# A change to a kernel

A Trainium2 kernel in raw Bass. Each change is traced through the code before it is run; then its result is given, and at the end why.

## The inputs

From the reference program:

~~~python
D_MODEL = 1024
BATCH = 1
SEQ = 512
DEPTH = 1
DEC_BATCH = 8
DEC_SEQ = 8
PAST_LEN = 256
PAGE_SIZE = 128
SSM_WIDTH = D_MODEL // 2
SSM_GROUP = 16
N_SSM_GROUPS = SSM_WIDTH // SSM_GROUP
SSM_STATE = 64
DT_MIN = 1e-3
DT_MAX = 1e-1
HEAD_DIM = 64
N_Q_HEADS = (D_MODEL // 2) // HEAD_DIM
N_KV_HEADS = 2
GQA = N_Q_HEADS // N_KV_HEADS
CMP_LEN = 32
CMP_STRIDE = 16
SLC_BLOCK = 64
TOP_N = 8
WINDOW = 512
Q_BLOCK = 128
NEG_INF = -1e30
FORCE_BONUS = 1e4
Q_W = N_Q_HEADS * HEAD_DIM
KV_W = 2 * N_KV_HEADS * HEAD_DIM
NSA_GATE_W = 3 * N_Q_HEADS
D_IN_PROJ = SSM_WIDTH + Q_W + 3 * KV_W + NSA_GATE_W + 2 * D_MODEL
N_EXPERT_GROUPS = 4
EXPERTS_PER_GROUP = 4
N_EXPERTS = N_EXPERT_GROUPS * EXPERTS_PER_GROUP
TOP_K_INNER = 2
D_FF_EXPERT = 256
MOE_CHUNK = 2048
PLE_DIM = 256
RMS_EPS = 1e-6
kernel_name = "hybrid_s5_nsa_hmoe_decode_step"
~~~

The reference program's inputs, by name, type and shape:

~~~text
x_prompt: float32 [1, 512, 1024]
x_sample: float32 [8, 8, 1024]
p_prompt: float32 [1, 1, 512, 256]
p_sample: float32 [1, 8, 8, 256]
cache_cmp_kv: float32 [1, 20, 128, 2, 2, 64]
cache_slc_kv: float32 [1, 20, 128, 2, 2, 64]
cache_win_kv: float32 [1, 8, 256, 2, 2, 64]
state_ssm: float32 [1, 8, 32, 64, 2]
page_table: int32 [8, 2]
norm1_g: float32 [1, 1024]
w_in: float32 [1, 1024, 3864]
ssm_lam_re: float32 [1, 32, 64]
ssm_lam_im: float32 [1, 32, 64]
ssm_log_dt: float32 [1, 32]
ssm_b_re: float32 [1, 32, 64, 16]
ssm_b_im: float32 [1, 32, 64, 16]
ssm_c_re: float32 [1, 32, 16, 64]
ssm_c_im: float32 [1, 32, 16, 64]
ssm_d: float32 [1, 512]
w_glu: float32 [1, 512, 512]
b_glu: float32 [1, 512]
cmp_pe: float32 [1, 2, 32, 64]
cmp_w1: float32 [1, 2, 32, 64, 64]
cmp_w2: float32 [1, 2, 64, 64]
w_ssm_out: float32 [1, 512, 1024]
w_nsa_out: float32 [1, 512, 1024]
w_o: float32 [1, 1024, 1024]
norm2_g: float32 [1, 1024]
w_route_group: float32 [1, 1024, 4]
b_route_group: float32 [1, 4]
w_route_expert: float32 [1, 1024, 16]
b_route_expert: float32 [1, 16]
w_exp_gate: float32 [1, 16, 1024, 256]
w_exp_up: float32 [1, 16, 1024, 256]
w_exp_down: float32 [1, 16, 256, 1024]
w_ple: float32 [1, 256, 1024]
w_ple_gate: float32 [1, 1024, 1024]
final_norm_g: float32 [1024]
~~~

## The kernel

This version passes the check below. Parts that the changes do not touch are left out, as marked.

~~~python
from contextlib import ExitStack
import math
import numpy as np
import concourse.bass as bass
from concourse import mybir
F32 = mybir.dt.float32
BF16 = mybir.dt.bfloat16
I32 = mybir.dt.int32
ALU = mybir.AluOpType
ACT = mybir.ActivationFunctionType
X = mybir.AxisListType.X
P = 128
D = 1024
KD = D // P
NP_, NSEQ, NDEC = 512, 8, 8
ROWS = NP_ + NSEQ * NDEC
# ... lines 17 to 19 left out
PAST = 256
# ... lines 21 to 25 left out
HD, NH, NKV, GQA = 64, 8, 2, 4
KVW = 256
COL_Q, COL_KV, COL_GA, COL_GB = 512, 1024, 1816, 2840
NKVG = 3 * KVW + 3 * NH
SCALE = HD ** -0.5
NEG = -1e30
CL, CS = 32, 16
CT0 = CL
CTOK = CT0 + NP_ + NSEQ * PAST
NBLK = CTOK // CS - 1
CJ_P = CT0 // CS
CJ_S = CJ_P + NP_ // CS
SJ = PAST // CS
# ... lines 39 to 41 left out
MAXR = -(-ROWS // CAP)
# ... lines 43 to 45 left out
class Plan:
    def __init__(self):
        self.at, self.by, self.count, self.order = {}, {}, {}, []
    def add(self, key, engine):
        self.at[key] = len(self.order)
        self.order.append(key)
# ... lines 52 to 55 left out
def attention_items():
    items = []
    for t in range(NSEQ // 2):
        items += [("sc", t, 0, 0), ("s", t, 1, 0), ("s", t, 2, 0)]
    return items
ITEMS = attention_items()
GROUPS = []
for _i, _it in enumerate(ITEMS):
    if GROUPS and (ITEMS[GROUPS[-1][-1]][:3] == _it[:3]):
        GROUPS[-1].append(_i)
# ... lines 66 to 95 stand in the diff
    b, r, half = UNITS[u]
    return list(range(b + 1)) + (["c"] if r == 1 else [])
COMPRESS = {0: [("pre", 0, 1), ("pre", 0, 2)], 1: [("pre", 0, 3), ("gelu", 0, 0)],
            2: [("pre", 1, 0), ("kc", 0, 0), ("pre", 1, 1), ("cs", 0, 0), ("pre", 1, 2)], 3: [("pre", 1, 3), ("gelu", 1, 0)],
            4: [("vcp", 0, 0), ("vcs", 0, 0)]}
CACHED_AT = {6: 0, 7: 2, 8: 4, 9: 6}
def prompt_steps():
    steps, waiting, turned = [("pre", 0, 0)], [], []
    def value(v, c):
        if v == "cached":
            return
        steps.append(("v", v, c))
        if UNITS[v][1:] == (1, 1) and c == "c":
            steps.append(("o", UNITS[v][0], 0))
    def turn_some(last):
        steps.extend(("t", v, c) for v, c in waiting)
# ... lines 112 to 115 left out
    for i in range(len(UNITS) + U_LAG):
        if i < len(UNITS):
            steps.append(("s", i, 0))
            steps.append(("e", i, 0))
        rest = [("e", i, 1)] if i < len(UNITS) else []
        if i in COMPRESS:
            steps += rest + COMPRESS[i]
            rest = []
        if i % 4 == 2 and 2 < i < len(UNITS):
            rest.append(("cs", i // 4, 0))
# ... lines 126 to 128 left out
        for turn in turns:
            waiting.append(turn)
# ... lines 131 to 170 left out
def second_norm_steps():
    steps = [("xT", 0, 0), ("wo", 0, 1), ("xT", 1, 0), ("wo", 1, 1), ("xT", 0, 1), ("xT", 2, 0), ("wo", 4, 1)]
# ... lines 173 to 177 left out
def embedding_steps():
    left = [("product",) + job for job in PP_JOBS[len(PP_JOBS) - PP_LEFT:] + [(NT - 1, 0)]]
    steps = left[0:1] + [("turn", 0, 0)] + left[1:]
# ... lines 181 to 187 left out
def entry_steps():
    steps = [("turn", 0), ("u", 0), ("turn", 1)]
# ... lines 190 to 192 left out
def make_plan():
# ... lines 194 to 257 left out
        elif what in ("rt", "rb"):
# ... lines 259 to 265 left out
    for what, t, c in embedding_steps():
        if what == "turn":
            for k in range(2):
                p.add(("x2T", t, k), "act")
        elif what == "product":
# ... lines 271 to 275 left out
WEIGHTS = [("u", ("u", NT - 1)), ("kv0", ("kv", NT - 1)), ("kv1", ("kv", NT - 1)), ("g0", ("gb", 1, 1)),
           ("g1", ("gb", 3, 1)), ("q", ("q", 3, 1)), ("g2", ("gb", 5, 1)), ("g3", ("gb", 7, 1)), ("glu", ("glu", 3, 1)),
           ("w1k0", None), ("w1k1", None),
           ("so", ("ab", KD - 1, 1)), ("no", ("bb", KD - 1, 1)), ("wo0", ("wo", NT - 1, 1)), ("wo1", ("wo", NT - 2, 1)),
# ... lines 280 to 282 left out
def build(nc, I, O):
    (y_prompt, y_sample, o_cmp_p, o_slc_p, o_win_p, o_ssm_p, o_cmp_s, o_slc_s, o_win_s, o_ssm_s) = O
    u_dram = nc.dram_tensor("u_rows", (ROWS, SSM_W), F32).ap()
    g_dram = nc.dram_tensor("gate_rows", (NSEQ * NDEC, 3 * NH), F32).ap()
    tg_dram = nc.dram_tensor("gates_by_features", (KD, P, 2, ROWS), F32).ap()
    k_dram = nc.dram_tensor("kernel_taps", (GRP, NG, P), F32).ap()
    h2_dram = nc.dram_tensor("h2_rows", (ROWS, D), F32).ap()
# ... lines 290 to 293 left out
    with ExitStack() as ctx:
        def sem(name):
            return ctx.enter_context(nc.semaphore(name))
        def sb(name, shape, dt=F32, stack=ctx):
            return stack.enter_context(nc.sbuf_tensor(name, shape, dt))
        def flat(t):
            return (t if isinstance(t, bass.AP) else t[:]).rearrange("p a b -> p (a b)")
        ps = ctx.enter_context(nc.psum_tensor("ps", [P, 8, 512], F32))
# ... lines 302 to 308 stand in the diff
        ones_b = sb("ones_b", [P, P], BF16)
        msk_b = sb("msk_b", [P, NT, NE], BF16)
        ebase = sb("ebase", [P, NE])
# ... lines 312 to 314 left out
        ptab = sb("ptab", [1, 2 * NSEQ], I32)
        ring = [sb(f"w_slot{i}", [P, 4096]) for i in range(NW)]
        hT = sb("hT", [P, KD, ROWS])
        gates = flat(hT).rearrange("p (m w n) -> p m w n", m=4, w=2)
        kv = sb("kv", [P, NT, NKVG])
        tgate = sb("tgate", [P, NT, 3 * NH])
        tgate_s = sb("tgate_s", [P, 4, 3])
        qg_t = sb("qg", [P, 2 * 4 * ROWS])
        qT = qg_t[:, 0:4 * ROWS].rearrange("p (g n) -> p g n", g=GQA)
        gluT = qg_t[:, 4 * ROWS:].rearrange("p (k n) -> p k n", k=4)
# ... lines 325 to 327 left out
        with ExitStack() as s5:
# ... lines 329 to 333 left out
            zgT = vt[:].rearrange("p a b -> p (a b)")[:, 0:4 * ROWS].rearrange("p (k n) -> p k n", k=4)
# ... lines 335 to 338 left out
            stage_b = flat(gluT).rearrange("p (b w n) -> p b w n", b=4, w=2)
            xg = xg_t[:, 0:NG * NCH].rearrange("p (g n) -> p g n", g=NG)
            hst = sb("hst", [P, 2, NS, NCH], stack=s5)
            fin = sb("fin", [P, 2, 1 + NSEQ, NS], stack=s5)
# ... lines 343 to 362 left out
        with ExitStack() as late:
            onsaT = sb("onsaT", [P, 4, ROWS], stack=late)
            ab_out = [(flat(qT) if m < 4 else flat(kv))[:, ROWS * (m % 4):ROWS * (m % 4 + 1)] for m in range(KD)]
            with ExitStack() as at:
                caches = sb("caches", [P, 2, NSEQ, 2, KVW], stack=at)
                kvct_t = sb("kvct", [P, 2 * CTOK], stack=at)
                kvct = kvct_t[:].rearrange("p (k i g) -> p k i g", k=2, i=CS)
                kts = kvct_t[:, 0:2 * NSEQ * PAST].rearrange("p (r s n) -> p r s n", r=2, s=NSEQ)
                pe_r = flat(hT)[0:2 * CL, 4096:4096 + 2 * HD].rearrange("p (u d) -> p u d", u=2)
                w2 = flat(hT)[:, 4224:4224 + 2 * P].rearrange("p (k e) -> p k e", k=2)
                rawc = flat(hT)[:, 0:NSEQ * 2 * KVW].rearrange("p (s u n) -> p s u n", s=NSEQ, u=2)
                cx = sb("cx", [P, 2, 2, NBLK], stack=at)
                cc = sb("cc", [P, 2], stack=at)
                kc = sb("kc", [P, NBLK], stack=at)
                kcbd = sb("kcbd", [P, NKV, 32], stack=at)
# ... lines 378 to 388 stand in the diff
                w_p = sb("w_p", [P, len(UNITS), 2, 2], stack=at)
# ... lines 390 to 407 stand in the diff
                mt = sb("mt", [P, 2, HALF], stack=fin_s)
                hn = sb("hn", [P, 2, D], stack=fin_s)
                w_rt = sb("w_rt", [P, KD, 32], stack=fin_s)
# ... lines 411 to 416 left out
                wdn = flat(merged)[:, 0:4 * D].rearrange("p (u k n) -> p u k n", u=2, k=2)
# ... lines 418 to 425 left out
                lgT = flat(actT[:, 0])[:, 0:2 * P].rearrange("p (u n) -> p u n", u=2)
# ... lines 427 to 435 left out
                base = sb("base", [P, 2, NT], stack=fin_s)
# ... lines 437 to 443 left out
                ysb = flat(onsaT)[:, 0:2 * D].rearrange("p (u n) -> p u n", u=2)
                hg = flat(hT)[:, 0:2 * D].rearrange("p (u n) -> p u n", u=2)
                row_at = flat(hT)[:, 4 * D:4 * D + 2 * P].rearrange("p (u n) -> p u n", u=2)
                row_atT = flat(hT)[:, 4 * D + 2 * P:4 * D + 4 * P].rearrange("p (u n) -> p u n", u=2)
                hgT = flat(hT)[:, 2 * D:4 * D].rearrange("p (u k n) -> p u k n", u=2, k=KD)
                yg = wgu[:].rearrange("p u w k n -> p (u w k n)")[:, 0:4 * D].rearrange("p (u c n) -> p u c n", u=2, c=2)
                p_in = flat(kv)[:, 0:NT * PLE].rearrange("p (t n) -> p t n", t=NT)
                pT = flat(kv)[:, NT * PLE:NT * PLE + 2 * ROWS].rearrange("p (k n) -> p k n", k=2)
                gf = flat(kv)[:, NT * PLE + 2 * ROWS:NT * PLE + 2 * ROWS + D]
                pps = [qg_t[:, 1024 + D * t:1024 + D * t + D] for t in range(3)] + [hn[:, 1], hn[:, 0]]
                tpg = flat(qT)[:, 0:1024].rearrange("p (u n) -> p u n", u=2)
# ... lines 455 to 467 left out
        glu_made, fin_out, outs = sem("glu_made"), sem("states_written"), sem("outputs_written")
        gates_made, gd_out, gs_ld = sem("gates_made"), sem("gates_written"), sem("sample_gates_loaded")
        pt_ld = sem("page_table_loaded")
# ... lines 471 to 484 stand in the diff
        gu_ld, wd_ld = ([sem(f"{w}_weights_loaded{u}") for u in range(2)] for w in ("gate_up", "down"))
        h2_out = [sem(f"h2_written{u}") for u in range(2)]
        msk_made, pos_made, rounds_made = sem("choices_made"), sem("slots_made"), sem("rounds_made")
# ... lines 488 to 509 left out
        w_parts = {"g%d" % i: 2 for i in range(KD // 2)} | {"q": KD * NKV, "w1k0": NKV, "w1k1": NKV, "no": NKV}
# ... lines 511 to 516 left out
        def wk(name, n, at=0, k=KD):
# ... lines 518 to 522 left out
        def _(sp):
            xp = I["x_prompt"][0].rearrange("(t p) d -> p t d", p=P)
            xs = I["x_sample"].rearrange("s q d -> (s q) d")
            def rows(src, t, dst):
                a = src[0][:, t, :] if t < 4 else src[1]
                return sp.dma_start(dst[0:TILES[t], t, :], a)
            def load_weights(name):
# ... lines 530 to 566 left out
                elif name == "no":
                    for h in range(NKV):
                        sp.dma_start(wk("no", D, 0, 4)[HD * h:HD * h + HD],
                                     I["w_nsa_out"][0].rearrange("(h m d) n -> h d m n", h=NKV, m=GQA)[h]).then_inc(s, 16)
# ... lines 571 to 574 left out
            rows((xp, xs), 0, x_in).then_inc(x_ld[0], 16)
            load_weights("u")
            for t in range(1, NT):
                rows((xp, xs), t, x_in).then_inc(x_ld[t], 16)
# ... lines 579 to 586 left out
            sp.wait_ge(*emptied(("kv", NT - 1)))
            for n, (op, os) in enumerate(((o_cmp_p, o_cmp_s), (o_slc_p, o_slc_s), (o_win_p, None))):
                sp.dma_start(op[0, 0].rearrange("(t p) a h d -> p t (a h d)", p=P),
                             kv[:, 0:4, KVW * n:KVW * n + KVW]).then_inc(outs, 16)
                if os is not None:
                    sp.dma_start(os[0].rearrange("s q a h d -> (s q) (a h d)"),
                                 kv[0:64, 4, KVW * n:KVW * n + KVW]).then_inc(outs, 16)
            for s in range(NSEQ):
                sp.dma_start(o_win_s[0, s, PAST:PAST + NDEC].rearrange("q a h d -> q (a h d)"),
                             kv[NDEC * s:NDEC * s + NDEC, 4, 2 * KVW:3 * KVW]).then_inc(outs, 16)
# ... lines 597 to 607 left out
            for a in range(2):
                for k in range(NKV):
                    for g in range(GQA):
                        row = 64 * a + 32 * k + NDEC * g
                        sp.dma_start(tgate_s[row:row + NDEC], gv[a, k, g]).then_inc(gs_ld, 16)
# ... lines 613 to 665 left out
            sp.wait_ge(pe_done, PLAN.done(("o", len(GROUPS) - 1)))
            sp.wait_ge(*emptied(("o", len(GROUPS) - 1)))
            for t in range(NT):
                rows((xp, xs), t, x).then_inc(x_res, 16)
            sp.dma_start(w_rt[:, :, 0:4], I["w_route_group"][0].rearrange("(k p) n -> p k n", p=P)).then_inc(rt_ld, 16)
            sp.dma_start(w_rt[:, :, 4:20], I["w_route_expert"][0].rearrange("(k p) n -> p k n", p=P)).then_inc(rt_ld, 16)
            sp.dma_start(b_rt[:, 0:4], I["b_route_group"].broadcast_to([P, 4])).then_inc(rt_ld, 16)
            sp.dma_start(b_rt[:, 4:20], I["b_route_expert"].broadcast_to([P, 16])).then_inc(rt_ld, 16)
# ... lines 674 to 688 left out
            sp.dma_start(gf, I["final_norm_g"].rearrange("(o n) -> o n", o=1).broadcast_to([P, D])).then_inc(gf_ld, 16)
# ... lines 690 to 727 left out
        def _(pool):
            count = [0]
            def link(ins):
                count[0] += 1
                ins.then_inc(pool_step, 1)
                pool.wait_ge(pool_step, count[0])
            link(pool.memset(ident[:], 0.0))
            link(pool.affine_select(out=ident[:], in_=ident[:], compare_op=ALU.not_equal, fill=1.0, base=0,
                                    pattern=[[-1, P]], channel_multiplier=1))
            pool.tensor_copy(ident_b[:], ident[:]).then_inc(consts, 1)
            link(pool.memset(causal[:], 0.0))
            pool.affine_select(out=causal[:], in_=causal[:], compare_op=ALU.is_ge, fill=NEG, base=0,
                               pattern=[[-1, P]], channel_multiplier=1).then_inc(consts, 1)
# ... lines 741 to 745 left out
            link(pool.affine_select(out=tri_b[:], in_=tri_b[:], compare_op=ALU.is_ge, fill=1.0, base=0,
                                    pattern=[[-1, P]], channel_multiplier=1))
            pool.iota(ebase[:], [[CAP, NE]], base=0, channel_multiplier=0, allow_small_or_imprecise_dtypes=True).then_inc(consts, 1)
# ... lines 749 to 758 left out
            pr = pw[:, :, 0, :].rearrange("p t s -> p s t").unsqueeze(3).broadcast_to(n9)
            pi = pw[:, :, 1, :].rearrange("p t s -> p s t").unsqueeze(3).broadcast_to(n9)
            cr = cst[:, 0].unsqueeze(2).broadcast_to(n9)
            ci = cst[:, 1].unsqueeze(2).broadcast_to(n9)
# ... lines 763 to 774 left out
            pool.tensor_tensor(uc, uc, d_b[:].unsqueeze(1).broadcast_to([NCH, CH, SSM_W]), ALU.mult).then_inc(ud_made, 1)
            pool.wait_ge(pe_done, PLAN.done(("gb", KD - 1, 1)))
            for n in range(NKV):
                lo, hi = HD * n, HD * (1 - n)
                for v in (w1(0), w1(1), w2):
                    pool.memset(v[lo:lo + HD, :, hi:hi + HD], 0.0).then_inc(w_cmp_zero, 1)
                pool.wait_ge(w_cmp_zero, 3 * (n + 1))
            pool.wait_ge(fin_out, 32)
            pool.wait_ge(glu_made, 8)
            link(pool.memset(cm01[:], 1.0))
# ... lines 785 to 809 stand in the diff
                    p4 = probs[i % PBUFS][:, 0:4 * n].rearrange("p (h n) -> p h n", h=4)
                    pool.wait_ge(pr_wts, i + 1)
                    pool.tensor_tensor(p4, p4, w_p[:, i].rearrange("p a b -> p (a b)").unsqueeze(2).broadcast_to([P, 4, n]), ALU.mult
                                       ).then_inc(pr_scaled, 1)
            pool.wait_ge(pe_done, PLAN.done(("o", len(GROUPS) - 1)))
            pool.wait_ge(*emptied(("o", len(GROUPS) - 1)))
# ... lines 816 to 819 left out
            pool.iota(slot_no[:], [[1, P]], base=0, channel_multiplier=0, allow_small_or_imprecise_dtypes=True)
            pool.iota(row_f[:, 0], [[P, NT]], base=0, channel_multiplier=0, allow_small_or_imprecise_dtypes=True)
            pool.iota(row_f[:, 1], [[0, NT]], base=0, channel_multiplier=1, allow_small_or_imprecise_dtypes=True).then_inc(slot_nos, 1)
# ... lines 823 to 889 left out
        def _(pe):
# ... lines 891 to 894 left out
            def finish(ins):
                ins.then_inc(pe_done, 1)
            def product(out, pairs):
                for n, (a, b) in enumerate(pairs):
                    ins = pe.matmul(out, a, b, start=(n == 0), stop=(n == len(pairs) - 1))
                return ins
# ... lines 901 to 947 left out
            for t in range(NT - 1):
                p = TILES[t]
                for c in range(2):
                    o = begin(("kv", t, c))
                    pe.wait_ge(*w_need[f"kv{c}"])
# ... lines 953 to 1064 left out
            pe.wait_ge(w2_ld, 16 * NKV)
            pe.wait_ge(w_cmp_zero, 3 * NKV)
# ... lines 1067 to 1090 left out
            for what, i, c in PROMPT:
# ... lines 1092 to 1096 left out
                elif what == "cs":
                    at = SLOT_OF["c", i]
                    if i == 0:
                        pe.wait_ge(cmp_taken, COMPRESSED["kc", 0])
# ... lines 1101 to 1123 left out
                elif what == "t":
# ... lines 1125 to 1141 left out
                    for kh in range(NKV):
# ... lines 1143 to 1151 left out
                elif what == "v":
# ... lines 1153 to 1158 left out
                    elif first:
                        pe.wait_ge(cmp_taken, COMPRESSED[("kc", "vcs")[b], 0])
                    if (i, c) == (2, "c"):
                        pe.wait_ge(cmp_taken, COMPRESSED["vcp", 0])
                    vcol = KVW * r + P
                    rows = 32 if c == "c" else P
                    for kh in range(NKV):
                        lo = HD * kh
                        v = vcp[0:32, lo:lo + HD] if c == "c" else kv[:, c, vcol + lo:vcol + lo + HD]
                        ins = pe.matmul(ps[lo:lo + HD, 6 + b % 2, 256 * half:256 * half + 256], v,
                                        ptp[0:rows, at % PTS, 256 * kh:256 * kh + 256], start=first, stop=(r == 1 and c == "c"),
                                        skip_group_check=True)
                    ins.then_inc(pr_values, 1)
            pe.wait_ge(pr_exp, N_SLOTS)
            for eng in ("act", "dve"):
# ... lines 1174 to 1180 stand in the diff
                    cut = slice(HALF * h, HALF * h + HALF)
                    o = begin(("ab", m, h))
                    pe.wait_ge(glu_made, 8)
                    pe.wait_ge(*w_need["so"])
                    finish(product(o[:, 0:HALF], [(wk("so", D, 0, 4)[:, j, P * m:P * m + P], gluT[:, j, cut]) for j in range(4)]))
                    continue
# ... lines 1187 to 1201 stand in the diff
                    at = 0
                    for c, n in enumerate(item_keys(ITEMS[i])):
                        ins = pe.transpose(o[0:n, P * c:P * c + P], pb[:, i % (T_LAG + 1), at:at + n], ident[:])
                        at += n
                    finish(ins)
                elif what == "value":
                    g = GROUP_OF[i]
                    pe.wait_ge(*emptied(("t", i)))
                    if g >= 2 and i == GROUPS[g][0]:
                        pe.wait_ge(s_gath, g - 1)
# ... lines 1212 to 1228 stand in the diff
            pe.wait_ge(*w_need["no"])
            for m in range(KD):
                for h in range(2):
                    cut = slice(HALF * h, HALF * h + HALF)
                    o = begin(("bb", m, h))
                    finish(product(o[:, 0:HALF], [(wk("no", D, 0, 4)[:, j, P * m:P * m + P], onsaT[:, j, cut]) for j in range(4)]))
            pe.wait_ge(merged_made, 2 * KD)
            def through_w_o(t, c):
# ... lines 1237 to 1242 left out
                finish(product(o[0:p, :], [(merged[:, k, P * t:P * t + p], wk(f"wo{c}", 512)[:, k]) for k in range(KD)]))
            def embedding_product(t, c):
# ... lines 1245 to 1249 left out
                finish(product(o[0:TILES[t], :], [(pT[:, k, P * t:P * t + TILES[t]], wk("ple", D, 0, 2)[:, k, 512 * c:512 * c + 512])
# ... lines 1251 to 1402 left out
        def turn(eng, i, copy, take, empty):
            kind, b = ITEMS[i][0], ITEMS[i][1]
            o = take(("t", i))
            if i > V_LAG - T_LAG:
                eng.wait_ge(s_val, i - (V_LAG - T_LAG))
# ... lines 1408 to 1413 left out
        def turned_probs(eng, i, c, copy):
# ... lines 1415 to 1420 left out
            rows = 32 if c == "c" else P
# ... lines 1422 to 1424 left out
            copy(ptp[0:rows, n % PTS], ps[0:rows, 4 + at % 2, :]).then_inc(pr_took[TAKEN_BY[i, c][0]], 1)
# ... lines 1426 to 1437 left out
        def _(act):
# ... lines 1439 to 1454 left out
            act.dma_start(ldt[:], I["ssm_log_dt"].broadcast_to([P, 2 * NS])).then_inc(par_ld, 16)
# ... lines 1456 to 1463 left out
            act.dma_start(d_b[:], I["ssm_d"].broadcast_to([NCH, SSM_W])).then_inc(par_ld, 16)
# ... lines 1465 to 1481 left out
            act.wait_ge(drained["act"], PLAN.by[("kv", NT - 1)][1])
            for t in range(NT):
                p = TILES[t]
                act.activation(tgate[0:p, t], kv[0:p, t, 3 * KVW:], ACT.Tanh, scale=0.5).then_inc(gates_made, 1)
# ... lines 1486 to 1550 left out
            copy(None, kt[:, :, NP_:ROWS], o[:, 0:P].rearrange("p (r n) -> p r n", r=2))
            for what, i, c in PROMPT:
# ... lines 1553 to 1557 left out
                elif what == "e":
# ... lines 1559 to 1563 left out
                    for kh in range(NKV):
# ... lines 1565 to 1572 left out
            for what, i in attention_steps():
                if what == "score":
                    kind = ITEMS[i][0]
                    o = take(("s", i))
                    n = sum(item_keys(ITEMS[i]))
                    if i > T_LAG:
                        act.wait_ge(pe_done, PLAN.done(("t", i - T_LAG - 1)))
                    act.wait_ge(s_max, i + 1)
                    if kind == "sc":
                        empty(act.activation(pb[:, i % (T_LAG + 1), 0:n], sct[:, 0:n], ACT.Exp, bias=nm[:, i:i + 1], accum_out=rs[:, i:i + 1]))
                    else:
                        empty(act.activation(pb[:, i % (T_LAG + 1), 0:n], o[:, 0:n], ACT.Exp, bias=nm[:, i:i + 1], accum_out=rs[:, i:i + 1]))
                elif what == "turn" and i % 2 == 0:
                    turn(act, i, lambda d, s: act.activation(d, s, ACT.Copy), take, empty)
                elif what == "ab":
# ... lines 1588 to 1594 stand in the diff
            def turned_half(t):
                o = take(("xT", t, 0))
                copy(None, hT[:, 0:4, P * t:P * t + TILES[t]], o.rearrange("p (k n) -> p k n", k=4)[:, :, 0:TILES[t]])
            def squares(t):
# ... lines 1599 to 1709 left out
        def _(dve):
            count = [0]
            def link(ins):
                count[0] += 1
                ins.then_inc(dve_step, 1)
                dve.wait_ge(dve_step, count[0])
            def tt(out, a, b, op):
                return dve.tensor_tensor(out, a, b, op)
# ... lines 1718 to 1845 left out
            with dve.Fori(0, NPC - 1) as c:
# ... lines 1847 to 1854 left out
                dve.tensor_tensor(hst[:, :, :, nxt], hst[:, :, :, nxt], walk[:, 2].unsqueeze(3), ALU.add
# ... lines 1856 to 1858 left out
            nine = [P, 1 + NSEQ, NS]
            hv = [hst[:, r, :, NPC - 1:NCH].rearrange("p s c -> p c s") for r in range(2)]
            a8 = [pw[:, CH, r].unsqueeze(1).broadcast_to(nine) for r in range(2)]
# ... lines 1862 to 1887 left out
            dve.wait_ge(fin_out, 32)
            dve.wait_ge(masks, 1)
            link(dve.tensor_scalar(rowi[:, 1:2], rowi[:, 0:1], 7, None, ALU.bitwise_and))
# ... lines 1891 to 1900 stand in the diff
            link(dve.tensor_scalar(csneg[:, 0], csneg[:, 0], rowf[:, 3:4], None, ALU.subtract))
            link(dve.tensor_scalar(csneg[:, 2], csneg[:, 0], float(SJ - 2), NEG, ALU.is_gt, ALU.mult))
            link(tt(csneg[:, 1], csneg[:, 1], csneg[:, 2], ALU.add))
            def compressed(what, k):
# ... lines 1905 to 1909 left out
                elif what == "kc":
                    dve.wait_ge(masks, 2)
                    for h in range(NKV):
                        dve.tensor_copy(kcbd[HD * h:HD * h + HD, h], ps[HD * h:HD * h + HD, 6, CJ_P:CJ_P + 32])
                    ins = dve.tensor_copy(kc[:], ps[:, 6, 0:NBLK])
                elif what == "vcp":
                    ins = dve.tensor_copy(vcp[:], ps[0:32, 7, 0:P])
                else:
                    link(dve.memset(vcs[:], 0.0))
                    dve.tensor_copy(vcs[:, 0:3], ps[0:32, 7, 0:3 * P].rearrange("p (t n) -> p t n", t=3))
                    ins = dve.tensor_copy(vcs[0:31, 3], ps[0:31, 7, 3 * P:4 * P])
# ... lines 1921 to 1924 left out
            h8 = [P, NH, 32]
            sv = sct[:].rearrange("p (h j) -> p h j", h=NH)
            pv = pc[:].rearrange("p (h j) -> p h j", h=NH)
            def gates_of(b, r):
                return tgate[:, b].rearrange("p (k m r) -> p r m k", k=NKV, m=GQA)[:, r]
            for what, i, c in PROMPT:
                if (what, c) == ("pre", 3) or what in ("kc", "vcp", "vcs"):
                    compressed(what, i)
                elif what == "cs":
                    at = SLOT_OF["c", i]
                    dve.wait_ge(pr_scores, at + 1)
                    v = ps[:, 2 * (at % 2), 0:256].rearrange("p (h j) -> p h j", h=NH)
                    link(tt(sv, v, cmneg[:, i:i + 1].broadcast_to(h8), ALU.add))
                    link(dve.tensor_reduce(mx8[:], sv, axis=X, op=ALU.max))
                    tt(sv, sv, mx8[:].unsqueeze(2).broadcast_to(h8), ALU.subtract).then_inc(pr_max, 1)
# ... lines 1940 to 1946 left out
                elif what == "cw":
                    dve.wait_ge(pr_exp, SLOT_OF["c", i] + 1)
                    link(dve.tensor_reduce(rs8[:], pv, axis=X, op=ALU.add))
                    link(tt(pv, pv, cm01[:, i:i + 1].broadcast_to(h8), ALU.mult))
                    link(dve.reciprocal(w_c[:], rs8[:]))
                    link(tt(w_c[:].rearrange("p (m k) -> p m k", k=NKV), w_c[:].rearrange("p (m k) -> p m k", k=NKV), gates_of(i, 0), ALU.mult))
                    tt(pv, pv, w_c[:].unsqueeze(2).broadcast_to(h8), ALU.mult).then_inc(pc_ready, 1)
# ... lines 1954 to 1964 left out
            for what, i in attention_steps():
                if what == "score":
                    kind, b, r, h = ITEMS[i]
                    o = take(("s", i))
                    n = sum(item_keys(ITEMS[i]))
                    if kind == "s":
                        dve.tensor_reduce(nm[:, i:i + 1], o[:, 0:n], axis=X, op=ALU.max, negate=True).then_inc(s_max, 1)
                    else:
# ... lines 1973 to 1975 left out
                        if m < 32:
                            link(dve.memset(sct[:, 0:32], NEG))
                        link(tt(sct[:, 0:m], o[:, 0:m], csneg[:, 1, 0:m], ALU.add))
                        dve.tensor_reduce(nm[:, i:i + 1], sct[:, 0:32], axis=X, op=ALU.max, negate=True).then_inc(s_max, 1)
                elif what == "turn" and i % 2:
                    turn(dve, i, lambda d, s: dve.tensor_copy(d, s), take, empty)
                elif what == "gather":
                    g = i
                    last = GROUPS[g][-1]
# ... lines 1985 to 2007 stand in the diff
                    at = NP_ + 2 * NDEC * b
                    for e in range(NKV):
                        dv = onsaT[HD * e:HD * e + HD, :, at:at + 2 * NDEC].rearrange("p m (a q) -> p a m q", a=2)
                        so = o[HD * e:HD * e + HD, 0:P].rearrange("p (a k m q) -> p a k m q", a=2, k=NKV, m=GQA)[:, :, e]
                        ins = dve.tensor_copy(dv, so)
                    empty(ins)
            for m in range(KD):
                for h in range(2):
                    dve.wait_ge(tg_ld[m % 4], 16 * (m // 4 + 1))
                    cut = slice(HALF * h, HALF * h + HALF)
                    dve.wait_ge(*emptied(("ab", m, h)))
# ... lines 2019 to 2038 left out
            tt(w_rt[:, :, 0:20], w_rt[:, :, 0:20], g_cols[:, 1].unsqueeze(2).broadcast_to([P, KD, 20]), ALU.mult).then_inc(rt_scaled, 1)
# ... lines 2040 to 2133 left out
            with dve.Fori(0, rounds) as j:
# ... lines 2135 to 2170 left out
                dve.tensor_copy(flat(row_atT), ps[:, 2, 0:2 * P]).then_inc(rows_ready, 1)
# ... lines 2172 to 2226 left out
def kernel(**inputs):
# ... lines 2228 to 2230 left out
    arrays, ins, outs = {}, {}, []
# ... lines 2232 to 2234 left out
        ins[name] = nc.dram_tensor(f"in_{name}", a.shape, mybir.dt.from_np(a.dtype), kind="ExternalInput").ap()
    for i, shape in enumerate(_OUTS):
        outs.append(nc.dram_tensor(f"out_{i}", shape, F32, kind="ExternalOutput").ap())
# ... lines 2238 to 2240 left out
~~~

## The check

Each version is built for the chip and then run in the instruction-level simulator with its race detector on. The run must end, and the outputs must be finite and agree with the reference within bounds. A version can fail by a data race, a semaphore race, a deadlock, NaN or inf, wrong values, a read of memory that it has not written, or a refusal by the build. The simulator fills memory that was never written with NaN and refuses most reads of bytes that still belong to an earlier tile.

## Change 1, to the kernel above

~~~diff
--- before.py
+++ after.py
@@ -66,30 +66,28 @@
     else:
         GROUPS.append([_i])
 GROUP_OF = {i: g for g, m in enumerate(GROUPS) for i in m}
-T_LAG, V_LAG, O_LAG = 3, 5, 2
+T_LAG, V_LAG, O_LAG = 1, 2, 1
 def item_keys(it):
     return [32] if it[0] == "sc" else [128, 128, 64]
 AB_JOBS = [(m, h) for m in range(KD) for h in range(2)]
 def attention_steps():
-    steps, late = [], []
+    steps, late, jobs = [], [], list(range(len(AB_JOBS)))
     n = len(ITEMS)
     for i in range(n + V_LAG + O_LAG):
         if i < n:
             steps.append(("score", i))
-        if 0 <= i - T_LAG < n:
-            steps.append(("turn", i - T_LAG))
         if 0 <= i - V_LAG < n:
             j = i - V_LAG
             steps.append(("value", j))
-            if j == GROUPS[GROUP_OF[j]][-1]:
-                steps.append(("gather", GROUP_OF[j]))
-                if ITEMS[j][2] == 2:
-                    late.append((i + O_LAG, GROUP_OF[j]))
+            steps.append(("gather", GROUP_OF[j]))
+            if ITEMS[j][2] == 2:
+                late.append((i + O_LAG, GROUP_OF[j]))
+        if 0 <= i - T_LAG < n:
+            steps.append(("turn", i - T_LAG))
         if late and late[0][0] == i:
             steps.append(("out", late.pop(0)[1]))
-        if i >= n:
-            steps.append(("ab", i - n))
-    return steps + [("ab", j) for j in range(V_LAG + O_LAG, len(AB_JOBS))]
+        steps.append(("ab", jobs.pop(0)))
+    return steps + [("ab", j) for j in jobs]
 UNITS = [(b, r, half) for b in range(4) for r in (2, 1) for half in range(2)]
 U_LAG, PBUFS, PTS, AT_ONCE = 2, 3, 6, 2
 def unit_chunks(u):
@@ -302,7 +300,6 @@
         ident = sb("ident", [P, P])
         ident_b = sb("ident_b", [P, P], BF16)
         causal = sb("causal", [P, P], BF16)
-        new_mask = sb("new_mask", [P, 4, 64], BF16)
         g_cols = sb("g_cols", [P, 2, KD])
         g_rows = sb("g_rows", [2 * KD + 4, P])
         tri_b = sb("tri_b", [P, P], BF16)
@@ -378,11 +375,12 @@
                 vcp = sb("vcp", [32, P], stack=at)
                 vcs = sb("vcs", [32, 4, P], stack=at)
                 kt = sb("kt", [P, 2, ROWS], stack=at)
-                qpad = sb("qpad", [P, NSEQ, P], stack=at)
+                new_mask = sb("new_mask", [P, NSEQ, 64], BF16, stack=at)
+                qs = sb("qs", [P, NSEQ, GQA * NDEC], stack=at)
                 work = sb("work", [P, 10, 512], stack=at)
                 probs = [flat(hT)[:, 0:2048], flat(hT)[:, 2048:4096], flat(work[:, 0:4])]
                 ptp = work[:, 4:10]
-                pb, pt, ob, tmp_o = work[:, 0:4], work[:, 4:7], work[:, 7:9], work[:, 9]
+                pb, pt, ob = work[:, 0:4], work[:, 4:7], work[:, 7]
                 pc = sb("pc", [P, 256], stack=at)
                 nm_p = sb("nm_p", [P, N_SLOTS, 2], stack=at)
                 rs_p = sb("rs_p", [P, N_SLOTS, 2], stack=at)
@@ -390,18 +388,17 @@
                 w_c = sb("w_c", [P, NH], stack=at)
                 sct = sb("sct", [P, 256], stack=at)
                 osd = sb("osd", [P, 2, 2, HD], stack=at)
+                w_s = sb("w_s", [P, 2, 2], stack=at)
                 nm = sb("nm", [P, len(ITEMS)], stack=at)
                 rs = sb("rs", [P, len(ITEMS)], stack=at)
                 mx8 = sb("mx8", [P, NH], stack=at)
                 rs8 = sb("rs8", [P, NH], stack=at)
-                w8 = sb("w8", [P, 2, NH], stack=at)
                 cm01 = sb("cm01", [P, 4, 32], stack=at)
                 cmneg = sb("cmneg", [P, 4, 32], stack=at)
                 csneg = sb("csneg", [P, 3, 32], stack=at)
-                sel4 = sb("sel4", [P, 4], stack=at)
                 rowi = sb("rowi", [P, 3], I32, stack=at)
                 rowf = sb("rowf", [P, 4], stack=at)
-                nmk = flat(work[:, 0:4])[:, 0:3 * 4 * 64].rearrange("p (i j n) -> p i j n", i=3, j=4)
+                nmk = flat(work[:, 0:4])[:, 0:3 * NSEQ * 64].rearrange("p (i j n) -> p i j n", i=3, j=NSEQ)
             with ExitStack() as fin_s:
                 merged = sb("merged", [P, KD, ROWS], stack=fin_s)
                 x = sb("x", [P, NT, D], stack=fin_s)
@@ -471,14 +468,13 @@
         w_cmp_zero, w2_ld, pe_ld, raw_ld = sem("w1_w2_zeroed"), sem("w2_loaded"), sem("embeddings_loaded"), [sem(f"raw_pages{i}") for i in range(NSEQ)]
         cache_ld = sem("caches_loaded")
         cmp_made, cmp_taken, cmp_g = sem("compressed_in_psum"), sem("compressed_taken"), sem("cmp_gelu")
-        masks, row_masks, qpad_made = sem("masks_made"), sem("row_masks_made"), sem("qpad_made")
+        masks, row_masks, qs_made = sem("masks_made"), sem("row_masks_made"), sem("qs_made")
         bglu_half, si_made = sem("glu_bias_halved"), sem("silu_made")
         s_max, s_val, s_gath = sem("score_max"), sem("values_done"), sem("values_taken")
         pr_scores, pr_max, pr_exp, pr_wts = sem("prompt_scores"), sem("prompt_max"), sem("prompt_exp"), sem("prompt_weights")
         pr_scaled, pc_ready, pr_turned, pr_values = sem("prompt_scaled"), sem("compressed_scaled"), sem("prompt_turned"), sem("prompt_values")
         pr_took = {"dve": sem("prompt_taken_dve"), "act": sem("prompt_taken_act")}
         pr_taken = sem("prompt_out_taken")
-        osd_made = sem("sample_outputs")
         merged_made = sem("merged_made")
         x_res, hn_made = sem("x_reloaded"), sem("hn_made")
         lg_made, lg_exp = sem("logit_diffs"), sem("logit_exps")
@@ -785,25 +781,15 @@
             link(pool.affine_select(out=cm01[:], in_=cm01[:], compare_op=ALU.is_ge, fill=0.0, base=-(CL - 1),
                                     pattern=[[P, 4], [-CS, 32]], channel_multiplier=1))
             pool.tensor_scalar(cmneg[:], cm01[:], -NEG, NEG, ALU.mult, ALU.add)
-            link(pool.memset(sel4[:], 1.0))
-            link(pool.affine_select(out=sel4[:], in_=sel4[:], compare_op=ALU.is_ge, fill=0.0, base=0,
-                                    pattern=[[-32, 4]], channel_multiplier=1))
-            link(pool.affine_select(out=sel4[:], in_=sel4[:], compare_op=ALU.is_ge, fill=0.0, base=31,
-                                    pattern=[[32, 4]], channel_multiplier=-1))
             link(pool.iota(rowi[:, 0:1], [[0, 1]], base=0, channel_multiplier=1))
             link(pool.iota(csneg[:, 0, :], [[1, 32]], base=0, channel_multiplier=0, allow_small_or_imprecise_dtypes=True))
-            pool.iota(nmk[:, 0], [[-16, 4], [1, 64]], base=0, channel_multiplier=0,
+            pool.iota(nmk[:, 0], [[-NDEC, NSEQ], [1, 64]], base=0, channel_multiplier=0,
                       allow_small_or_imprecise_dtypes=True).then_inc(masks, 1)
             pool.memset(kcbd[:], 0.0).then_inc(masks, 1)
-            link(pool.memset(qpad[:], 0.0))
             pool.wait_ge(*emptied(("q", 3, 1)))
-            for k in range(NKV):
-                for par in range(2):
-                    dstq = qpad[HD * k:HD * k + HD].rearrange("p (s two) n -> p s two n", two=2)[:, :, par,
-                                64 * par + 32 * k:64 * par + 32 * k + 32].rearrange("p s (g q) -> p s g q", g=GQA)
-                    srcq = qT[HD * k:HD * k + HD, :, NP_:ROWS].rearrange("p g (s two q) -> p s two g q", two=2, q=NDEC)[:, :, par]
-                    pool.tensor_copy(dstq, srcq).then_inc(qpad_made, 1)
-            pool.wait_ge(qpad_made, 4)
+            pool.tensor_copy(qs[:].rearrange("p s (g q) -> p s g q", g=GQA),
+                             qT[:, :, NP_:ROWS].rearrange("p g (s q) -> p s g q", q=NDEC)).then_inc(qs_made, 1)
+            pool.wait_ge(qs_made, 1)
             for what, i, _ in PROMPT:
                 if what == "w":
                     n = P * (UNITS[i][0] + 1)
@@ -1174,7 +1160,7 @@
                 pe.wait_ge(pr_took[eng], N_TAKEN[eng])
             pe.wait_ge(pr_taken, 4)
             pe.wait_ge(row_masks, 1)
-            pe.wait_ge(qpad_made, 4)
+            pe.wait_ge(qs_made, 1)
             for what, i in attention_steps():
                 if what == "ab":
                     m, h = AB_JOBS[i]
@@ -1187,15 +1173,24 @@
                 kind, b, r, h = ITEMS[i] if what in ("score", "turn", "value") else ITEMS[GROUPS[i][0]]
                 if what == "score":
                     o = begin(("s", i))
+                    rows = [(u, k, 64 * u + 32 * k) for u in range(2) for k in range(NKV)]
                     if kind == "s":
-                        product(o[:, 0:PAST], [(qpad[:, 2 * b + u], kts[:, r - 1, 2 * b + u]) for u in range(2)])
-                        for u in range(2):
-                            pe.matmul(o[:, PAST:PAST + 64], qpad[:, 2 * b + u], kt[:, r - 1, NP_:ROWS], start=(u == 0), stop=False)
-                        finish(pe.matmul(o[:, PAST:PAST + 64], ident_b[:], new_mask[:, b], start=False, stop=True))
+                        for u, k, at in rows:
+                            pe.matmul(o[at:at + 32, 0:PAST], qs[HD * k:HD * k + HD, 2 * b + u], kts[HD * k:HD * k + HD, r - 1, 2 * b + u],
+                                      start=True, stop=True)
+                        for u, k, at in rows:
+                            pe.matmul(o[at:at + 32, PAST:PAST + 64], qs[HD * k:HD * k + HD, 2 * b + u],
+                                      kt[HD * k:HD * k + HD, r - 1, NP_:ROWS], start=True, stop=False)
+                        for u, k, at in rows:
+                            ins = pe.matmul(o[at:at + 32, PAST:PAST + 64], ident_b[HD * k:HD * k + HD, HD * k:HD * k + 32],
+                                            new_mask[HD * k:HD * k + HD, 2 * b + u], start=False, stop=True)
                     else:
                         j = CJ_S + 2 * SJ * b
                         n = min(32, NBLK - j)
-                        finish(product(o[:, 0:n], [(qpad[:, 2 * b + u], kc[:, j:j + n]) for u in range(2)]))
+                        for u, k, at in rows:
+                            ins = pe.matmul(o[at:at + 32, 0:n], qs[HD * k:HD * k + HD, 2 * b + u], kc[HD * k:HD * k + HD, j:j + n],
+                                            start=True, stop=True)
+                    finish(ins)
                 elif what == "turn":
                     o = begin(("t", i))
                     pe.wait_ge(*emptied(("s", i)))
@@ -1212,17 +1207,23 @@
                     o = ps[:, RING + g % 2, :]
                     vcol = KVW * r + P
                     q = pt[:, i % (V_LAG - T_LAG + 1)]
+                    rows = [(u, k, 64 * u + 32 * k) for u in range(2) for k in range(NKV)]
                     if kind == "s":
-                        ins = product(o[:, 0:256].rearrange("p (a n) -> p a n", a=2),
-                                      [(q[:, P * c:P * c + P], caches[:, r - 1, 2 * b:2 * b + 2, c, P:KVW]) for c in range(2)]
-                                      + [(q[0:64, 256:384], kv[0:64, 4, vcol:vcol + P].unsqueeze(1).broadcast_to([64, 2, P]))])
+                        for c in range(2):
+                            for u, k, at in rows:
+                                pe.matmul(o[at:at + 32, 0:HD], q[:, P * c + at:P * c + at + 32],
+                                          caches[:, r - 1, 2 * b + u, c, P + HD * k:P + HD * k + HD], start=(c == 0), stop=False)
+                        for u, k, at in rows:
+                            ins = pe.matmul(o[at:at + 32, 0:HD], q[0:64, 256 + at:256 + at + 32],
+                                            kv[0:64, 4, vcol + HD * k:vcol + HD * k + HD], start=False, stop=True)
                     else:
-                        ins = pe.matmul(o[:, 0:256].rearrange("p (a n) -> p a n", a=2), q[0:32, 0:P],
-                                        vcs[0:32, b].unsqueeze(1).broadcast_to([32, 2, P]), start=True, stop=True)
+                        for u, k, at in rows:
+                            ins = pe.matmul(o[at:at + 32, 0:HD], q[0:32, at:at + 32], vcs[0:32, b, HD * k:HD * k + HD],
+                                            start=True, stop=True)
                     ins.then_inc(s_val, 1)
                 elif what == "out":
                     o = begin(("o", i))
-                    pe.wait_ge(osd_made, b + 1)
+                    pe.wait_ge(s_gath, i + 1)
                     ins = pe.transpose(o[:, 0:P], osd[:, b % 2], ident[:])
                     finish(ins)
             pe.wait_ge(*emptied(("o", len(GROUPS) - 1)))
@@ -1588,7 +1589,7 @@
                     m, h = AB_JOBS[i]
                     o = take(("ab", m, h))
                     if (m, h) == (0, 0):
-                        act.wait_ge(qpad_made, 4)
+                        act.wait_ge(qs_made, 1)
                     elif (m, h) == (4, 0):
                         act.wait_ge(outs, 16 * (3 + 2 + NSEQ + 1))
                     copy(None, ab_out[m][:, HALF * h:HALF * h + HALF], o[:, 0:HALF])
@@ -1891,10 +1892,8 @@
             link(dve.tensor_scalar(rowi[:, 2:3], rowi[:, 0:1], 6, None, ALU.logical_shift_right))
             dve.tensor_copy(rowf[:, 0:1], rowi[:, 1:2])
             link(dve.tensor_copy(rowf[:, 1:2], rowi[:, 2:3]))
-            dve.tensor_scalar(rowf[:, 2:3], rowf[:, 1:2], 8.0, None, ALU.mult)
             link(dve.tensor_scalar(rowf[:, 3:4], rowf[:, 1:2], 16.0, None, ALU.mult))
-            link(dve.scalar_tensor_tensor(rowf[:, 0:1], rowf[:, 1:2], 8.0, rowf[:, 0:1], ALU.mult, ALU.add))
-            dve.tensor_scalar(nmk[:, 1], nmk[:, 0], rowf[:, 2:3], NEG, ALU.is_lt, ALU.mult)
+            dve.tensor_scalar(nmk[:, 1], nmk[:, 0], 0.0, NEG, ALU.is_lt, ALU.mult)
             link(dve.tensor_scalar(nmk[:, 2], nmk[:, 0], rowf[:, 0:1], NEG, ALU.is_gt, ALU.mult))
             tt(new_mask[:], nmk[:, 1], nmk[:, 2], ALU.add).then_inc(row_masks, 1)
             dve.tensor_scalar(csneg[:, 1], csneg[:, 0], rowf[:, 3:4], NEG, ALU.is_lt, ALU.mult)
@@ -1985,23 +1984,20 @@
                     kind, b, r, h = ITEMS[last]
                     o = ps[:, RING + g % 2, :]
                     dve.wait_ge(s_val, last + 1)
-                    w = w8[:, g % 2]
+                    w = w_s[:, g % 2]
                     link(dve.reciprocal(w[:, 0:1], rs[:, last:last + 1]))
-                    link(dve.tensor_scalar(w[:, 4:8], sel4[:], w[:, 0:1], tgate_s[:, b, r:r + 1], ALU.mult, ALU.mult))
-                    wb = w[:, 4:8].unsqueeze(2).broadcast_to([P, 4, HD])
-                    ov = o[:, 0:256].rearrange("p (h n) -> p h n", h=4)
-                    dst = ob[:, b % 2, 0:256] if r == 0 else tmp_o[:, 0:256]
-                    ins = tt(dst.rearrange("p (h n) -> p h n", h=4), ov, wb, ALU.mult)
-                    ins.then_inc(s_gath, 1)
-                    dve.wait_ge(s_gath, g + 1)
-                    if r:
-                        link(tt(ob[:, b % 2, 0:256], ob[:, b % 2, 0:256], tmp_o[:, 0:256], ALU.add))
-                    if r == 2:
-                        ow = ob[:, b % 2, 0:256].rearrange("p (h n) -> p n h", h=4)
+                    link(tt(w[:, 1:2], w[:, 0:1], tgate_s[:, b, r:r + 1], ALU.mult))
+                    if r == 0:
+                        dve.tensor_scalar(ob[:, 0:HD], o[:, 0:HD], w[:, 1:2], None, ALU.mult).then_inc(s_gath, 1)
+                    elif r == 1:
+                        dve.scalar_tensor_tensor(ob[:, HD:2 * HD], o[:, 0:HD], w[:, 1:2], ob[:, 0:HD], ALU.mult, ALU.add).then_inc(s_gath, 1)
+                    else:
                         if b >= 2:
                             dve.wait_ge(*emptied(("o", GROUP_OF[ITEMS.index(("s", b - 2, 2, 0))])))
-                        dve.tensor_reduce(osd[:, b % 2, 0], ow, axis=X, op=ALU.add)
-                        dve.tensor_reduce(osd[:, b % 2, 1], ow, axis=X, op=ALU.add).then_inc(osd_made, 1)
+                        for e in range(2):
+                            ins = dve.scalar_tensor_tensor(osd[:, b % 2, e], o[:, 0:HD], w[:, 1:2], ob[:, HD:2 * HD], ALU.mult, ALU.add)
+                        ins.then_inc(s_gath, 1)
+                    dve.wait_ge(s_gath, g + 1)
                 elif what == "out":
                     b = ITEMS[GROUPS[i][0]][1]
                     o = take(("o", i))
~~~

### Trace

1. The hunks, in order.
- Lags go from 3/5/2 to 1/2/1. Each trip now runs score, value, gather, turn, out, ab, with one `ab` per trip from trip 0.
- `new_mask` moves from `ctx` into `at` as [P,8,64]. `qpad` becomes `qs` [P,8,32]; `nmk` doubles to 1536 columns.
- `ob` becomes one slot. `tmp_o`, `w8` and `sel4` go, and `w_s` comes.
- Semaphore `qpad_made` becomes `qs_made`; `osd_made` goes.
- Pool: one copy fills `qs`; the `nmk` iota changes.
- PE: score and value products are cut into four 32-row outputs; `out` waits on `s_gath`.
- Act: the (0,0) wait changes name and count.
- DVE: the masks and the gather are rewritten.

2. Items and trips. `ITEMS` has 12 entries with distinct first three fields, so each group holds one item and g = i. The loop runs 12+2+1 = 15 trips and pops jobs 0 to 14; job 15 trails. No pop meets an empty list. Trip 0 is s0, ab0. Trip 1 is s1, t0, ab1. Trip 2 is s2, value 0, gather 0, t1, ab2. Trip 5 is s5, value 3, gather 3, t4, out 2, ab5. Trip 14 is out 11, ab14. The plan maker's attention lines are left out; all printed engine loops iterate `attention_steps()`.

3. Can the shorter lags overwrite `pb`? Its slot is i % 2. The exp of item i waits for `PLAN.done(("t", i - T_LAG - 1))`, which is t(i-2), the last reader of that slot. t(i-2) is issued in trip i-1, ahead of s i. The four slots of `work[:, 0:4]` cover the two needed.

4. Can `pt` be overwritten? The slot is i % 2 in the value read. `turn` waits `s_val` >= i-1 when i > 1, so values 0 to i-2 are finished, and value i-2 was the slot's reader. Value i-1 uses the other slot. The exact copy lines of `turn` are left out.

5. Is there a cycle of waits? In trip k PE issues s k, then value k-2, which needs `emptied(("t", k-2))`, done by Act or DVE in trip k-1. Then t(k-1) needs `emptied(("s", k-1))`, done by Act in trip k-1. Value g also needs `s_gath` >= g-1, which is gather g-2 on DVE in trip g, two trips before. DVE in trip k takes s k, then waits `s_val` >= k-1 from value k-2, which precedes t(k-1) on PE; DVE turns after that, in the same order. Act waits `s_max` k+1, raised before DVE's gather. In trip 14, DVE's out 11 needs only PE's transpose, which needs `s_gath` >= 12 from gather 11 in trip 13. Each edge points to an earlier step, so no cycle forms on the printed lines.

6. `sct` is rewritten three items later. Does Act's read of it end first? DVE takes s(i+3), which PE issues after t i (trip i+1), and t i waited `emptied(("s", i))`, signalled by Act's exp. The order holds transitively.

7. `ab` now runs amid attention and writes over `qT` and `kv`. For m < 4 it covers the first 4*576 columns of `qg_t`; `gluT` starts exactly there. Prompt scores were issued earlier on PE, and the Trainium skill's TensorE page says matmuls complete in program order, so `take(("ab",...))` covers them. The Pool read of `qT` is covered by `act.wait_ge(qs_made, 1)`, matching the single increment. For m >= 4 the columns are 0 to 2303 of `kv`. The values still read `kv[0:64, 4, ...]`, which begins at 4*792 = 3168, so there is no overlap. The output DMAs are guarded by the `outs` wait at (4,0), kept at 16*14; one of its fourteen increments is issued in lines left out. `glu_made` and the "so" weights are waited for on PE; the old order also ran early `ab` jobs before the last `out`.

8. Score operands. `qs[p, s, 8g+q]` is copied from `qT[:, :, NP_:ROWS]`, shapes [128,8,4,8] on both sides, both in SBUF, legal for Pool. For (u,k) the stationary is 64 partitions from 64k and 32 columns; the moving operand starts at the same partition; the output starts at 64u+32k, so 0, 32, 64 or 96. The TensorE page admits these four starts. The old block-padded `qpad` placed the same product on the same rows.

9. Do row tiles collide in one PSUM bank? k=0 uses row tile 0 and writes quadrants 0 and 2; k=1 uses row tile 64 and writes 1 and 3. The skill's PSUM page also quotes a warning that different row tiles may not access one bank at a time, while its measured error is for one bank × quadrant. No quadrant here receives scores from both row tiles, and the mask product keeps row tile k. The quoted broader rule leaves some risk with the checker.

10. Do the starts destroy partial sums? Columns 0:256 are single closed products. The start on 256:320 clears written bits of that bank × quadrant, leaving finished data. The mask then adds into 256:320, whose bits the preceding product set. Values start at c=0 in each quadrant and add for c=1 and the new tokens. Four groups are open together, but in four quadrants, which the same page calls independent. These products lack `skip_group_check`; how the group check counts partitions is not shown.

11. Mask values. `nmk[:,0]` is n-8s. DVE marks n-8s < 0 and n-8s > `rowf[:,0]`, which is p & 7 now that the multiply-add is gone. The identity slice gives output row 64u+32k+j the mask row 64k+j, whose low three bits are j & 7, the query index. The sequence is 2b+u. This agrees with the `kt` columns 8s+q. `nmk[:,1]` and `[:,2]` are written before the linked wait and read after it. 1536 columns fit the 2048 of `work[:, 0:4]`. Prompt `probs[2]` is written only after DVE's later `pr_max`.

12. Moved memory. `new_mask` now shares space with the S5 scope. DVE writes it after `masks` >= 1, which Pool raises after `fin_out` 32 and `glu_made` 8, the same guards under which Pool writes `cm01`. `at` loses 4096+64+16 bytes and gains 1024+1024+16, so space shrinks.

13. Gather. The value lands in `o[:, 0:64]` on all 128 rows, so the row weight 1/rs times `tgate_s` suffices without `sel4`. r=0 writes `ob[0:64]`; r=1 reads it and writes 64:128; r=2 reads that and writes both halves of `osd`. Each gather ends with a wait on `s_gath` g+1, which closes DVE's own read-after-write. Each instruction has one PSUM tensor. For b=2 the `osd` slot is guarded by `emptied` of out b=0, trip 5 against trip 10. PE reads `osd` only at `s_gath` >= i+1, replacing `osd_made`. The `out` copy takes rows k = e from half e, so duplicate halves are right.

14. Value slices. `q[:, P*c+at : +32]` pairs with cache columns 128+64k, and `vcs[0:32, b, 64k:...]` with the same rows, equal to the parts `sel4` used to select. Every row read has been turned.

15. Weighing. No certain fault appears. The riskiest access is the four-quadrant interleaving in one bank, closed by `at = 64u+32k` giving each quadrant one row tile and one open group. What remains is a stricter check or an unseen plan line. The forecast is a pass.

Verdict before the run: it passes the check (chance of passing: 80 in 100).

### Result

The version passed the check. It also gave the right result on a Trainium2 chip.

## Why change 1 passed

A near version failed with a data race:

~~~text
PsumBankConflict: PSUM bank conflict (core 0): PE WRITE(ps) and the earlier PE WRITE(ps) both use PSUM bank 5, partitions 32-63, and nothing orders them: the earlier instruction is PE instruction #1479 and engine PE is only synchronized with PE instructions through #1465. PSUM collision: two Tensor Engine matmuls from different row tiles (stationary operands at SBUF partitions 64 and 0, tiling mode 64x32) write the same PSUM bank quadrant (partitions 32-63 and 32-63) without ordering. The PE array runs different row tiles of one tiling mode concurrently; on trn2 this is NRT error 1004 (PSUM_COLLISION) at 4 or more fp32 columns per matmul and silently wrong sums at 1-2 columns.
[cut]
~~~

From that version to this one (the hunks that bear on the fault; 5 others are left out):

~~~diff
--- before.py
+++ after.py
@@ -1183,6 +1183,6 @@
                                       kt[HD * k:HD * k + HD, r - 1, NP_:ROWS], start=True, stop=False)
                         for u, k, at in rows:
-                            ins = pe.matmul(o[at:at + 32, PAST:PAST + 64], ident_b[64 * u:64 * u + 64, at:at + 32],
-                                            new_mask[64 * u:64 * u + 64, b], start=False, stop=True)
+                            ins = pe.matmul(o[at:at + 32, PAST:PAST + 64], ident_b[HD * k:HD * k + HD, HD * k:HD * k + 32],
+                                            new_mask[HD * k:HD * k + HD, 2 * b + u], start=False, stop=True)
                     else:
                         j = CJ_S + 2 * SJ * b
~~~

Four 32-row groups share one PSUM bank, and their stationaries start at partitions 0 and 64. The measured rule on the PSUM skill page, repeated by the message, is that TensorE writes from different row tiles of one tiling mode must not meet unordered in one bank × quadrant. Program order on PE does not separate them.

Scores use `qs[HD * k:HD * k + HD, ...]`, so k=0 writes quadrants 0 and 2 from row tile 0, and k=1 writes 1 and 3 from row tile 64. The mask product adds into the same quadrants. Its operands `ident_b[HD * k:HD * k + HD, HD * k:HD * k + 32]` and `new_mask[HD * k:HD * k + HD, 2 * b + u]` keep row tile 64k, so each quadrant sees one row tile.

The near version took `ident_b[64 * u:64 * u + 64, at:at + 32]`. At u=0, k=1 that is row tile 0 writing partitions 32-63, where the k=1 score products came from row tile 64: the message's 64, 0 and 32-63. The earlier write is likely the `kt` product; the message does not name it. By the code, u=1, k=0 clashes likewise on 64-95. The near version on a chip: not run.

The page also quotes a broader rule, barring different row tiles from one bank at once; the message reports only a quadrant clash.

The trace in hindsight. The forecast was right. Step 9 decided it: no quadrant receives scores from both row tiles, "and the mask product keeps row tile k". Step 15 is false in "closed by `at = 64u+32k` giving each quadrant one row tile": the near version used the same `at` and collided; the stationary start `HD * k` in the mask product closes it. The pass settles for the checker step 9's doubt about two row tiles in one bank and step 10's about `skip_group_check`; the separate chip run gave the right result. The plan's attention lines (step 2), the body of `turn` (step 4), one `outs` increment (step 7) and the `probs[2]` writer (step 11) rested on lines left out.

To carry over. When a full-array product is cut into small matmuls that accumulate in one PSUM bank, list for each 32-partition quadrant the start partition of every stationary that writes it, mask or bias products included. Those of one tiling mode must share one row tile or be ordered by more than PE program order.
